# A change to a kernel

A Trainium2 kernel in raw Bass. Each change is traced through the code before it is run; then its result is given, and at the end why.

## The inputs

From the reference program:

~~~python
D_MODEL = 1024
BATCH = 1
SEQ = 1024
DEPTH = 1
GRID_W = 64
CTX_LEN = 256
RET_HEADS = 4
RET_DV = D_MODEL // (2 * RET_HEADS)
RET_DK = RET_DV // 2
HG_HEADS = 4
HG_DV = D_MODEL // (2 * HG_HEADS)
HG_DK = HG_DV
RET_QK_W = RET_HEADS * RET_DK
RET_V_W = RET_HEADS * RET_DV
HG_K_W = HG_HEADS * HG_DK
HG_V_W = HG_HEADS * HG_DV
PROJ_WIDTHS = (RET_QK_W, RET_QK_W, RET_V_W, RET_V_W, HG_K_W, HG_K_W, HG_K_W, HG_V_W, HG_V_W)
PROJ_W = sum(PROJ_WIDTHS)
CHUNK = 64
ROPE_BASE = 10000.0
EPS = 1e-6
N_EXPERTS = 32
TOP_K = 4
D_FF = D_MODEL
SWIGLU_LIMIT = 7.0
SWIGLU_ALPHA = 1.702
MOE_BLOCK = 128
kernel_name = "hybrid_retention_hgrn2_moe_dit"
_drawn_inputs = setup_inputs
def setup_inputs(seed: int = 0) -> dict:
    key = jax.random.key(seed)
    ks = jax.random.split(key, 20)
    f32 = jnp.float32
    sd = D_MODEL ** -0.5
    nrm = lambda k, s: jax.random.normal(k, s, f32)
    return {
        "x": nrm(ks[0], (BATCH, SEQ, D_MODEL)),
        "c": nrm(ks[1], (BATCH, D_MODEL)),
        "ctx": nrm(ks[2], (BATCH, CTX_LEN, D_MODEL)),
        "c_ctx": nrm(ks[3], (D_MODEL,)),
        "w_ada": nrm(ks[4], (DEPTH, D_MODEL, 6 * D_MODEL)) * sd,
        "b_ada": nrm(ks[5], (DEPTH, 6 * D_MODEL)) * 0.02,
        "norm_mix_w": 1.0 + 0.02 * nrm(ks[6], (DEPTH, D_MODEL)),
        "norm_ffn_w": 1.0 + 0.02 * nrm(ks[7], (DEPTH, D_MODEL)),
        "w_in": nrm(ks[8], (DEPTH, D_MODEL, PROJ_W)) * sd,
        "w_out": nrm(ks[9], (DEPTH, D_MODEL, D_MODEL)) * sd,
        "hg_lb": nrm(ks[10], (DEPTH + 1, 2, HG_K_W)) * 0.5,
        "hg_norm_w": 1.0 + 0.02 * nrm(ks[11], (DEPTH, HG_DV)),
        "router_w": nrm(ks[12], (DEPTH, D_MODEL, N_EXPERTS)) * sd,
        "router_b": nrm(ks[13], (DEPTH, N_EXPERTS)) * 0.01,
        "w1": nrm(ks[14], (DEPTH, N_EXPERTS, D_MODEL, 2 * D_FF)) * sd,
        "b1": nrm(ks[15], (DEPTH, N_EXPERTS, 2 * D_FF)) * 0.02,
        "w2": nrm(ks[16], (DEPTH, N_EXPERTS, D_FF, D_MODEL)) * (D_FF ** -0.5),
        "b2": nrm(ks[17], (DEPTH, N_EXPERTS, D_MODEL)) * 0.02,
        "norm_final_w": 1.0 + 0.02 * nrm(ks[18], (D_MODEL,)),
    }
def setup_inputs(seed=0):
    import zlib
    import numpy as np
    out = dict(_drawn_inputs(seed))
    spreads = {}
    factors = {'hg_lb': 2.714,
     'hg_norm_w': 2.982,
     'router_b': 2.855,
     'b1': 6.587,
     'b2': 8.0,
     'norm_final_w': 2.874}
    for name, (base, spread) in spreads.items():
        noise = np.random.default_rng([zlib.crc32(name.encode()), seed]).standard_normal(out[name].shape)
        drawn = base * np.exp(spread * noise) if base else spread * noise
        out[name] = jnp.asarray(drawn.astype(out[name].dtype))
    for name, factor in factors.items():
        out[name] = (out[name] * factor).astype(out[name].dtype)
    return out
~~~

## The kernel

This version passes the check below. Parts that the changes do not touch are left out, as marked.

~~~python
from contextlib import ExitStack
from itertools import accumulate
import numpy as np
import concourse.bass as bass
from concourse import mybir
F32 = mybir.dt.float32
F32R = mybir.dt.float32r
U32 = mybir.dt.uint32
I32 = mybir.dt.int32
ALU = mybir.AluOpType
ACT = mybir.ActivationFunctionType
AX = mybir.AxisListType
P = 128
# ... lines 14 to 16 left out
CT, LT = CTX // P, SEQ // P
NT = CT + LT
N = CTX + SEQ
HEADS = 4
# ... lines 21 to 35 left out
FINE = LEVELS[2:]
EARLY = 6
O_RQ, O_RK, O_RV, O_RG, O_HQ, O_ZF, O_ZB, O_HV, O_HG = 0, 256, 512, 1024, 1536, 2048, 2560, 3072, 3584
def constants():
    p = np.arange(P)
    f = np.float32
    out = {"ident": np.eye(P, dtype=f)}
# ... lines 43 to 72 left out
    def __init__(self, engine, sem, base=0):
        self.engine, self.sem, self.base, self.n = engine, sem, base, 0
# ... lines 75 to 78 left out
    def wait(self, n=None):
# ... lines 80 to 83 left out
class Machine:
# ... lines 85 to 92 left out
    def ps(self, name, shape=(P, 512), dt=F32):
# ... lines 94 to 106 left out
def modulate(nc, m, dram, keep):
    with ExitStack() as ctx:
# ... lines 109 to 124 left out
        tp = [t.ps(f"tp{i}") for i in range(TURNS)]
        pa = t.ps("pa")
        pr = [t.ps(f"pr{i}") for i in range(4)]
# ... lines 128 to 150 left out
        ident = keep["ident"]
        block = ctx.enter_context(nc.Block())
        @block.sync
        def _(sp):
            sp.dma_start(ident[:], dram["ident"]).then_inc(keep["const_in"], 16)
# ... lines 156 to 176 left out
        def _(act):
# ... lines 178 to 202 left out
        def _(v):
# ... lines 204 to 248 left out
        def _(pe):
            pe.wait_ge(keep["const_in"], 16)
            pe.wait_ge(c_in, 80)
            pe.transpose(pa[:, 64:104], rows[0:40, :], ident[0:40, 0:40]).then_inc(cols_turned, 1)
# ... lines 253 to 257 left out
            def turn(i):
                pe.wait_ge(normed, i + 1)
                for b in range(2):
# ... lines 261 to 263 left out
                    for k in range(4):
                        tt = pe.transpose(tp[n % TURNS][:, k * P:(k + 1) * P], xt[:, i, (4 * b + k) * P:(4 * b + k + 1) * P], ident[:])
# ... lines 266 to 282 left out
            for j in range(16):
                tt = pe.transpose(pa[:, 2 * j:2 * j + 2], adar[0:2, j // 4, j % 4 * P:(j % 4 + 1) * P], ident[0:2, 0:2])
# ... lines 285 to 292 left out
def hgrn2(nc, m, dram, keep):
    with ExitStack() as ctx:
        t = Machine(nc, ctx).stage(keep)
        HT = LT // 2
        HALF_TILE = LEVELS[0]
        HN = HT * P
        NL = len(LEVELS)
        DIFF = 8 * (NL - 1)
        NF, FB = len(FINE), 2 * FINE[0]
# ... lines 302 to 305 left out
        slots, slots_r, uT, ulo, uhi, ident = keep["slots"], keep["slots_r"], keep["uT"], keep["uT_r"], keep["uhi"], keep["ident"]
# ... lines 307 to 320 left out
        wk_at = nc.sbuf_base
        wk = t.sb("h_wk", [P, NL + 1, HN])
        wq_at = nc.sbuf_base
        wq = t.sb("h_wq", [P, NL, HN])
        first_at = nc.sbuf_base
        state = [t.sb(f"h_state{d}", [P, LT + 1, P]) for d in range(2)]
        keyB.append([t.sb(f"h_keyB1{d}", [P, HN]) for d in range(2)])
        cumB.append([t.sb(f"h_cumB1{d}", [P, HN]) for d in range(2)])
        first_pad = t.sb("h_pad", [P, PAIR])
        first_end = nc.sbuf_base
        st = [t.sb(f"h_st{i}", [P, P]) for i in range(2)]
        picked = t.sb("h_picked", [P, NF, FB])
        middle = t.sb("h_middle", [P, 2, 2, LT])
        near = [t.sb(f"h_near{i}", [P, FB]) for i in range(2)]
        val = t.sb("h_val", [P, NT, P])
        total = t.sb("h_total", [P, 2, NT])
        sq = t.sb("h_sq", [P, P])
        ms = t.sb("h_ms", [P, LT])
        eps = t.sb("h_eps", [P, 1])
        bound = t.sb("h_bound", [P, HEADS, 2, 3])
        far = t.sb("h_far", [P, P])
        masks = t.sb("h_masks", [P, NF, FB])
        nw = t.sb("h_nw", [P, P])
        qdec = [slots[2][:, d * SEQ:(d + 1) * SEQ] for d in range(2)]
        q = slots[3][:, 0:SEQ]
        gate = slots[3][:, SEQ:].rearrange("p (i n) -> p i n", n=P)
        gate_row = slots[3][:, SEQ:]
        vhi = [at(f"h_vhi{i}", WSLOT, wk_at + 4 * WSLOT * i) for i in range(2)]
        vout = [at(f"h_vout{i}", 512, wq_at + 4 * 512 * i, F32) for i in range(4)]
        g_raw = [at("h_graw", WSLOT, first_at, F32), slots[0]]
        g_lo = [at("h_glo", WSLOT, first_at), slots_r[0]]
        g_hi = [at("h_ghi", WSLOT, first_at + 4 * WSLOT), slots_r[1]]
        gout = [at(f"h_gout{i}", PAIR, first_at + 8 * WSLOT + 4 * PAIR * i, F32) for i in range(2)]
        assert first_at + 8 * WSLOT + 8 * PAIR <= first_end and early_at + 8 * WSLOT <= wk_at
        W, w_in = keep["h_W"], keep["h_w_in"]
        Wlo = [slots_r[0][:, i * D:(i + 1) * D].rearrange("p (k n) -> p k n", k=KT) for i in range(2)]
        Whi = [slots_r[1][:, i * D:(i + 1) * D].rearrange("p (k n) -> p k n", k=KT) for i in range(2)]
        pj = [t.ps(f"h_pj{i}") for i in range(2)]
        ps = [t.ps(f"h_ps{i}") for i in range(4)]
# ... lines 360 to 365 stand in the diff
        picked st_ready o_done squared root_ready o_ready early_high early_low rows_done rows_taken""".split()
        S = {x: t.sem("h_" + x) for x in names}
        v_out = [t.sem(f"h_v_out{i}") for i in range(4)]
        g_out = [t.sem(f"h_g_out{i}") for i in range(2)]
        gw_in = [t.sem(f"h_gw_in{i}") for i in range(2)]
        RNG = [(0, CTX), (CTX, CTX + 512), (CTX + 512, N)]
        assert nc.sbuf_base <= keep["rqk_at"]
        block = ctx.enter_context(nc.Block())
        def chunk_used(e, n):
            h, i = divmod(n, 3)
            sem, count = (("z_done", 6 * h + 3), ("z_done", 6 * h + 6), ("q_done", 2 * h + 2))[i]
            e.wait_ge(S[sem], count)
        def values_out(e):
            for i in range(4):
                e.wait_ge(v_out[i], 16 * ((NT - i + 3) // 4))
        def gates_out(e, n):
            for i in range(2):
                e.wait_ge(g_out[i], 16 * (n // 2))
        def group(h, i):
            return i if h == 0 else LT + GROUPS * h + i
        def group_read(e, n):
            if GROUPS <= n < GROUPS + LT:
                e.wait_ge(S["g_copied"], LT + n - GROUPS + 1)
                return
            h, i = divmod(n if n < GROUPS else n - LT, GROUPS)
            if i < 6:
                e.wait_ge(S["z_copied"], 6 * h + i + 1)
            else:
                e.wait_ge(S["q_ready"], 2 * h + i - 5)
        def pieces(x, h, d):
            a, b = (keyA, keyB) if x == "key" else (cumA, cumB)
            return (a[d][:], slice(0, AN)), (b[h % 2][d][:], slice(AN, N))
        def latent(x, h, d, half):
            a, b = (keyA, keyB) if x == "key" else (cumA, cumB)
            return b[h % 2][d][:] if half else a[d][:, CTX:]
        def gate_sigmoid(h):
            return last_sig[:] if h == HEADS - 1 else kdec[1][:, 0:SEQ]
        def gate_bank(x):
            return ps[x % 4] if x < LT else pj[x % 2]
# ... lines 405 to 407 left out
        def _(sp):
# ... lines 409 to 475 left out
        def _(pe):
            def values(x, which):
                tok = slice(x * P, (x + 1) * P)
                out = ps[x % 4]
# ... lines 480 to 493 left out
            def turned_products(h, i, chunk, a, z):
# ... lines 495 to 500 left out
                out = pj[n % 2][:, 0:z - a]
# ... lines 502 to 529 left out
            def early_rows(x):
                if x < 2:
                    pe.wait_ge(S["q_ready"], 2 * HEADS - 1 + x)
# ... lines 533 to 535 left out
                out = pj[x % 2]
# ... lines 537 to 544 left out
            def turn_keys(h, n):
# ... lines 546 to 552 left out
                for i in range(min(4, NT - 4 * g)):
                    c = 4 * g + i
                    tt = pe.transpose(tb[n % 2][:, i * P:(i + 1) * P], kdec[d][:, c * P:(c + 1) * P], ident[:])
                tt.then_inc(S["turned"], 1)
            def updates(h):
                pe.wait_ge(S["picked"], 2 * LT * h)
# ... lines 559 to 564 left out
                    for i in range(min(4, NT - 4 * g)):
                        c = 4 * g + i
                        mm = pe.matmul(ups[n][:, i * P:(i + 1) * P], ktok[d][:, c, :], val[:, c, :], start=True, stop=True)
                    mm.then_inc(S["u_done"], 1)
            def scores(h, j):
                half, i = divmod(j, HT)
                out = ps[j % 4]
                if j >= 4:
                    pe.wait_ge(S["picked"], 2 * (LT * h + j - 3))
                elif j == 0:
                    pe.wait_ge(S["states"], 2 * (LT + 1) * h + LT + 1)
                elif j == 3:
                    pe.wait_ge(S["states"], 2 * (LT + 1) * (h + 1))
                if i == 0:
                    pe.wait_ge(S["lev_ready"], 2 * h + half + 1)
                pe.matmul(out[:, 0:P], wk[:, NL, i * P:(i + 1) * P], q[:, j * P:(j + 1) * P], start=True, stop=True)
                for l, hl in enumerate(LEVELS[:2]):
                    for a in range(0, P, 2 * hl):
                        for key_at, query_at in ((a, a + hl), (a + hl, a)):
                            pe.matmul(out[key_at:key_at + hl, query_at:query_at + hl], wk[:, l, i * P + key_at:i * P + key_at + hl],
                                      wq[:, l, i * P + query_at:i * P + query_at + hl], start=True, stop=True)
                for r in range(NF):
                    for a in range(0, P, FB):
                        c = slice(i * P + a, i * P + a + FB)
                        mm = pe.matmul(out[a:a + FB, P + r * FB:P + (r + 1) * FB], wk[:, r + 2, c], wq[:, r + 2, c], start=True, stop=True)
                mm.then_inc(S["s_done"], 1)
            def output(h, j):
                n = LT * h + j
                if j == 0:
                    pe.wait_ge(S["dec_ready"], 6 * h + 6)
                    pe.wait_ge(S["states"], 2 * (LT + 1) * (h + 1))
                pe.wait_ge(S["picked"], 2 * n + 1)
                pe.wait_ge(S["st_ready"], n + 1)
                if j == HT:
                    pe.wait_ge(S["o_ready"], LT * h + HT)
                at = slice((j % HT) * P, (j % HT + 1) * P)
                pe.matmul(po[:, at], st[j % 2][:], val[:, CT + j, :], start=True, stop=False)
                for d in range(2):
                    pe.matmul(po[:, at], qdec[d][:, j * P:(j + 1) * P], state[d][:, j, :], start=False, stop=False)
                for a in range(0, P, FB):
# ... lines 605 to 610 stand in the diff
            values(1, (2,))
            for x in range(2, NT):
                values(x, (0, 1, 2))
            for i in range(6):
                gates_of_keys(0, i)
            queries(0, 0)
            queries(0, 1)
            for x in range(6):
                output_gates(x)
            turn_keys(0, 0)
            turn_keys(0, 1)
            for n in range(2, 6):
                output_gates(4 + n)
                turn_keys(0, n)
            output_gates(10)
            output_gates(11)
            updates(0)
            for x in range(12, 2 * LT):
                output_gates(x)
            for h in range(HEADS):
                more = h + 1 < HEADS
# ... lines 632 to 637 stand in the diff
                else:
                    early_rows(EARLY_FIRST)
                output(h, HT - 1)
                if more:
                    for i in range(3 if h else 1, 6):
                        gates_of_keys(h + 1, i)
# ... lines 644 to 652 stand in the diff
                output(h, LT - 1)
# ... lines 654 to 665 stand in the diff
        def _(act):
            def high_rows(x):
                j = 0 if x < 2 else 1 if x < 6 else 2
                tok = slice(x * P, (x + 1) * P)
                act.wait_ge(keep["u_ready"], KT * (j + 1))
                act.activation(uhi[:, :, tok], uT[:, :, tok], ACT.Copy).then_inc(S["u_high"], 1)
            def high_values(half):
                act.wait_ge(keep["hv_w_in"][half], 16)
                act.activation(vhi[half][:], slots[2 + half][:], ACT.Copy).then_inc(S["vw_high"], 1)
            def high_chunk(n):
                act.wait_ge(w_in[n % 2], 16 * (n // 2 + 1))
                act.activation(Whi[n % 2], W[n % 2], ACT.Copy).then_inc(S["cw_high"], 1)
            def high_gates(pair):
                act.wait_ge(gw_in[pair], 16)
                act.activation(g_hi[pair][:], g_raw[pair][:], ACT.Copy).then_inc(S["gw_high"], 1)
            def high_early(half):
                act.wait_ge(keep["p_w_in"][half], 16)
                act.wait_ge(S["u_done"], 6 * HEADS)
                act.activation(early_hi[half][:], slots[half][:], ACT.Copy).then_inc(S["early_high"], 1)
            def value(x):
                act.wait_ge(S["v_done"], x + 1)
                if x >= 4:
                    act.wait_ge(v_out[x % 4], 16 * (x // 4))
                act.activation(vout[x % 4][:], ps[x % 4][:], ACT.Copy).then_inc(S["v_copied"], 1)
            def output_gate(x):
                act.wait_ge(S["g_done"], x + 1)
                if x >= 2:
                    act.wait_ge(g_out[x % 2], 16 * (x // 2))
                act.activation(gout[x % 2][:], gate_bank(x)[:, 0:PAIR], ACT.Copy).then_inc(S["g_copied"], 1)
            def copy_z(h, i):
                d, j = divmod(i, 3)
                a, z = RNG[j]
                act.wait_ge(S["z_done"], 6 * h + i + 1)
                if j < 2 and h:
                    act.wait_ge(S["lev_ready"], 2 * h - 1)
                elif h >= 2:
                    act.wait_ge(S["lev_ready"], 2 * h - 2)
                to = keyA[d][:, a:z] if j < 2 else keyB[h % 2][d][:]
                act.activation(to, pj[i % 2][:, 0:z - a], ACT.Copy).then_inc(S["z_copied"], 1)
            def logs(h):
                for d in range(2):
                    act.wait_ge(S["z_copied"], 6 * h + 3 * d + 3)
                    for x, _ in pieces("key", h, d):
# ... lines 709 to 713 left out
                for d in range(2):
                    act.wait_ge(S["z_sig"], 4 * h + 2 * d + 2)
                    for (x, _), (to, _) in zip(pieces("key", h, d), pieces("cum", h, d)):
# ... lines 717 to 734 left out
            def query_sig(h, j):
                act.wait_ge(S["q_done"], 2 * h + j + 1)
                act.wait_ge(S["s_done"], LT * h)
                act.activation(q[:, j * 512:(j + 1) * 512], pj[j][:], ACT.Sigmoid).then_inc(S["q_sig"], 1)
# ... lines 739 to 753 left out
            def early_rows(x):
# ... lines 755 to 762 left out
                act.activation(keep["rqk"][:, row_of(x), :], pj[x % 2][:], ACT.Copy).then_inc(S["rows_taken"], 1)
            def first_level(h, half):
                act.wait_ge(S["s_done"], LT * h + half * HT)
# ... lines 766 to 771 left out
                for i in range(HT):
                    mf, mb = fwd[:, i, 0, HALF_TILE - 1:HALF_TILE], bwd[:, i, 1, 0:1]
                    act.activation(k4[:, i, 0], fwd[:, i, 0], ACT.Exp, scale=-1.0, bias=mf)
                    k = act.activation(k4[:, i, 1], bwd[:, i, 1], ACT.Exp, bias=middle[:, h % 2, 1, half * HT + i:half * HT + i + 1])
                k.then_inc(S["lev_exp"], 1)
                for i in range(HT):
                    mf, mb = fwd[:, i, 0, HALF_TILE - 1:HALF_TILE], bwd[:, i, 1, 0:1]
                    act.activation(q4[:, i, 0], bwd[:, i, 0], ACT.Exp, scale=-1.0, bias=mb)
                    k = act.activation(q4[:, i, 1], fwd[:, i, 1], ACT.Exp, bias=middle[:, h % 2, 0, half * HT + i:half * HT + i + 1])
# ... lines 781 to 789 left out
            def roots(h, half):
                act.wait_ge(S["o_done"], LT * h + (half + 1) * HT)
                act.wait_ge(S["o_ready"], LT * h)
                for j in range(half * HT, half * HT + HT):
                    if h or j:
                        act.wait_ge(S["squared"], LT * h + j)
                    act.activation(sq[:], po[:, (j % HT) * P:(j % HT + 1) * P], ACT.Square, accum_out=ms[:, j:j + 1]).then_inc(S["squared"], 1)
                act.wait_ge(S["squared"], LT * h + (half + 1) * HT)
                act.activation(ms[:, half * HT:(half + 1) * HT], ms[:, half * HT:(half + 1) * HT], ACT.Sqrt, scale=1.0 / P, bias=eps[:]).then_inc(S["root_ready"], 1)
# ... lines 799 to 883 left out
        def _(g):
# ... lines 885 to 894 left out
            def query_decays(h):
# ... lines 896 to 899 left out
                for half in range(2):
                    at = CTX + half * HN
                    g.tensor_tensor(c3(qdec[1][:, half * HN:(half + 1) * HN]), c3(cumb[:, at:at + HN])[:, :, P - 1:P].to_broadcast((P, HT, P)), c3(latent("cum", h, 1, half)), ALU.subtract).then_inc(S["pool_sub"], 1)
            def levels(h, half, which):
                g.wait_ge(S["s_done"], LT * h + half * HT)
# ... lines 905 to 935 left out
        def _(v):
# ... lines 937 to 958 left out
            def cumulate(h, d):
# ... lines 960 to 962 left out
                (a, _), (b, _) = pieces("cum", h, d)
# ... lines 964 to 966 left out
            def keys(h, d):
                v.wait_ge(S["logf"], 4 * h + 2 * d + 2)
                for x, _ in pieces("key", h, d):
                    v.tensor_scalar(x, x, bound[:, h, d, 2:3], bound[:, h, d, 1:2], ALU.mult, ALU.add).then_inc(S["keys_ready"], 1)
            def queries(h, j):
                v.wait_ge(S["q_sig"], 2 * h + j + 1)
                at = slice(j * 512, (j + 1) * 512)
                v.tensor_tensor(q[:, at], pj[j][:], q[:, at], ALU.mult).then_inc(S["q_ready"], 1)
            def middles(h, d):
# ... lines 976 to 979 left out
                for half in range(2):
                    c = latent("cum", h, d, half).rearrange("p (i n) -> p i n", n=P)[:, :, HALF_TILE - 1 + d]
                    v.tensor_scalar(middle[:, h % 2, d, half * HT:(half + 1) * HT], c, -1.0, None, ALU.mult).then_inc(S["middles"], 1)
# ... lines 983 to 988 left out
            def decayed_queries(h, d):
                v.wait_ge(S["exped"], 6 * h + 5 + d)
                v.wait_ge(S["q_ready"], 2 * h + 2)
                v.tensor_tensor(qdec[d], qdec[d], q, ALU.mult).then_inc(S["dec_ready"], 1)
            def level(h, half, l):
# ... lines 994 to 996 left out
                if l == 0:
                    v.wait_ge(S["s_done"], LT * h + half * HT)
# ... lines 999 to 1007 left out
            def states(h, d):
# ... lines 1009 to 1014 left out
                U = lambda i: ups[3 * d + i // 4][:, (i % 4) * P:(i % 4 + 1) * P]
# ... lines 1016 to 1023 left out
            def pick(h, j):
# ... lines 1025 to 1030 left out
                v.tensor_tensor(st[j % 2][:], ps[j % 4][:, 0:P], far[:], ALU.mult).then_inc(S["picked"], 1)
                v.tensor_tensor(picked[:], ps[j % 4][:, P:P + NF * FB].rearrange("p (r n) -> p r n", r=NF), masks[:], ALU.mult).then_inc(S["picked"], 1)
                v.wait_ge(S["picked"], 2 * n + 2)
                v.tensor_reduce(near[j % 2][:], picked[:].rearrange("p r n -> p n r"), AX.X, ALU.add).then_inc(S["st_ready"], 1)
            def finish(h, half):
                sl = slice(half * HT, half * HT + HT)
# ... lines 1037 to 1039 left out
                for j in range(half * HT, half * HT + HT):
                    v.scalar_tensor_tensor(gate[:, j, :], po[:, (j % HT) * P:(j % HT + 1) * P], ms[:, j:j + 1], gate[:, j, :], ALU.mult, ALU.mult).then_inc(S["o_ready"], 1)
# ... lines 1042 to 1062 left out
            for h in range(-1, HEADS):
                now, more = h >= 0, h + 1 < HEADS
                if now:
# ... lines 1066 to 1077 left out
                    pick(h, HT)
                if more:
                    cumulate(h + 1, 0)
                if now:
                    pick(h, HT + 1)
                    pick(h, HT + 2)
# ... lines 1084 to 1087 left out
                if now:
                    pick(h, HT + 3)
# ... lines 1090 to 1122 left out
def project_retention(nc, m, dram, keep):
    with ExitStack() as ctx:
# ... lines 1125 to 1136 left out
        pb = [t.ps(f"p_pb{i}") for i in range(4)]
        prow = t.ps("p_row")
        names = "w_high w_low done taken zeroed row_set ada_added row_summed row_ready row_out b_in trig_in g_sig turned_part turned".split()
        S = {x: t.sem("p_" + x) for x in names}
        w_in = keep["p_w_in"]
        JOBS = [(keep["rqk"], 0, NT - EARLY), (keep["rv"], 0, NT), (keep["rg"], CT, NT)]
        BASE = [0, NT - EARLY, 2 * NT - EARLY, 2 * NT - EARLY + LT]
        sc = keep["silu"]
        acc = keep["rg"][:].rearrange("p i n -> p (i n)")
        LANDS = 4
        land = [keep["rv"][:].rearrange("p i n -> p (i n)")[:, (i + 1) * D:(i + 2) * D] for i in range(LANDS)]
        ada_in = [t.sem(f"p_ada_in{i}") for i in range(LANDS)]
        CHUNKS = 4 * KT
        assert nc.sbuf_base <= keep["ret_top"]
        block = ctx.enter_context(nc.Block())
        @block.sync
        def _(sp):
            wa = dram["w_ada"][0].rearrange("(p k) n -> p k n", k=KT)
            def load_ada(n):
                k, c = divmod(n, 4)
                if n >= LANDS:
                    sp.wait_ge(S["ada_added"], n - LANDS + 1)
                sp.dma_start(land[n % LANDS], wa[:, k, (2 + c) * D:(3 + c) * D]).then_inc(ada_in[n % LANDS], 16)
            for n in range(LANDS):
                load_ada(n)
            sp.dma_start(adarow[:], dram["b_ada"][0, 2 * D:].rearrange("(r n) -> r n", n=512)).then_inc(S["b_in"], 16)
            for half in range(2):
                if half:
                    sp.wait_ge(keep["merged_out"], 16 * HEADS)
                load_row_weights(sp, dram, keep, 1, half)
            sp.dma_start(cos[:].rearrange("p a b -> p (a b)"), dram["cos"]).then_inc(S["trig_in"], 16)
            sp.dma_start(sin[:].rearrange("p a b -> p (a b)"), dram["sin"]).then_inc(S["trig_in"], 16)
            sp.dma_start(keep["dcol"][:], dram["retcols"]).then_inc(keep["decay_in"], 16)
            sp.dma_start(keep["decay"][:], dram["retdecay"]).then_inc(keep["decay_in"], 16)
            for n in range(LANDS, CHUNKS):
                load_ada(n)
            sp.wait_ge(S["done"], BASE[1])
            for half in range(2):
                load_row_weights(sp, dram, keep, 2, half)
            sp.wait_ge(S["row_ready"], 1)
            sp.dma_start(dram["ada_rows"][0].rearrange("(r n) -> r n", n=512), adarow[:]).then_inc(S["row_out"], 16)
            sp.wait_ge(S["row_out"], 16)
        @block.gpsimd
        def _(g):
# ... lines 1181 to 1186 stand in the diff
                    if n == 1 and i == 6:
                        pe.wait_ge(S["row_set"], 1)
                        pe.wait_ge(S["ada_added"], CHUNKS)
                        for j in range(KT):
                            mm = pe.matmul(prow[0:KT, :], row_of[:, j, :], acc[:, j * 512:(j + 1) * 512], start=(j == 0), stop=(j == KT - 1))
                        mm.then_inc(S["row_summed"], 1)
                    out = pb[x % 4]
                    if x >= 4:
                        pe.wait_ge(S["taken"], x - 3)
# ... lines 1196 to 1201 stand in the diff
                        pe.matmul(out[:], uhi[:, k, tok], slots_r[s][:, w], start=False, stop=False)
                        mm = pe.matmul(out[:], ulo[:, k, tok], whi[s][:, w], start=False, stop=(k == KT - 1))
                    mm.then_inc(S["done"], 1)
        @block.scalar
        def _(act):
            def high(n, half):
                i = (2 * n + half) % SLOTS
                act.wait_ge(w_in[i], 16 * ((2 * n + half) // SLOTS + 1))
                act.activation(whi[i][:], slots[i][:], ACT.Copy).then_inc(S["w_high"], 1)
            for n, (to, first, end) in enumerate(JOBS):
                if n == 2:
                    act.wait_ge(S["row_summed"], 1)
                for i in range(first, end):
                    x = BASE[n] + i - first
                    if n == 1 and i == 2:
                        act.wait_ge(S["ada_added"], CHUNKS)
                    if n + 1 < len(JOBS) and i - first in (2, 3):
                        high(n + 1, i - first - 2)
                    act.wait_ge(S["done"], x + 1)
                    if n < 2:
                        act.activation(to[:, i - first, :], pb[x % 4][:], ACT.Copy).then_inc(S["taken"], 1)
                    else:
                        act.activation(to[:, i - first, :], pb[x % 4][:], ACT.Sigmoid).then_inc(S["g_sig"], 1)
        @block.vector
        def _(v):
            def low(n, half):
                i = (2 * n + half) % SLOTS
                v.wait_ge(S["w_high"], 2 * (n - 1) + half + 1)
                v.tensor_tensor(slots_r[i][:], slots[i][:], whi[i][:].bitcast(F32), ALU.subtract).then_inc(S["w_low"], 1)
            def add_ada(n):
                k, c = divmod(n, 4)
                a = acc[:, c * D:(c + 1) * D]
                v.wait_ge(ada_in[n % LANDS], 16 * (n // LANDS + 1))
                if k == 0:
                    v.tensor_scalar(a, land[n % LANDS], sc[:, 0, k:k + 1], None, ALU.mult).then_inc(S["ada_added"], 1)
                else:
                    v.wait_ge(S["ada_added"], n - 3)
                    v.scalar_tensor_tensor(a, land[n % LANDS], sc[:, 0, k:k + 1], a, ALU.mult, ALU.add).then_inc(S["ada_added"], 1)
            v.memset(row_of[:], 0.0).then_inc(S["zeroed"], 1)
# ... lines 1241 to 1243 left out
            for i in range(1, NT):
                if i in (4, 5):
                    low(1, i - 4)
                for _ in range(3):
# ... lines 1248 to 1253 left out
            v.tensor_tensor(adarow[:], prow[0:KT, :], adarow[:], ALU.add).then_inc(S["row_ready"], 1)
# ... lines 1255 to 1280 left out
def retention(nc, m, dram, keep):
    with ExitStack() as ctx:
# ... lines 1283 to 1295 left out
        tb = [t.ps(f"r_tb{i}") for i in range(2)]
        pu = [t.ps(f"r_pu{i}") for i in range(3)]
        ps = t.ps("r_ps")
        po = [t.ps(f"r_po{i}") for i in range(2)]
        names = """eps_set dve kd_ready qd_ready qk_turned qd_turned qT_ready kT_ready qdT_ready
        u_done states_ready s_done st_ready o_done squared root_ready inverted o_ready""".split()
        S = {x: t.sem("r_" + x) for x in names}
        o = keep["ret_o"]
        ident = keep["ident"]
        both = lambda h: rqk[:, CT:, h * P:(h + 1) * P]
# ... lines 1306 to 1308 left out
        def _(sp):
# ... lines 1310 to 1312 left out
        @block.tensor
        def _(pe):
            def turn_qk(h):
                pe.wait_ge(S["qdT_ready"], 2 * h)
                for g in range(2):
                    for i in range(4):
                        tt = pe.transpose(tb[g][:, i * P:(i + 1) * P], rqk[:, CT + 4 * g + i, h * P:(h + 1) * P], ident[:])
                    tt.then_inc(S["qk_turned"], 1)
            def turn_qd(h):
                pe.wait_ge(S["qd_ready"], h + 1)
                for g in range(2):
                    pe.wait_ge(S["qT_ready"], 2 * h + g + 1)
                    pe.wait_ge(S["kT_ready"], 2 * h + g + 1)
                    for i in range(4):
                        tt = pe.transpose(tb[g][:, i * P:(i + 1) * P], qd[h % 2][:, 4 * g + i, :], ident[:])
                    tt.then_inc(S["qd_turned"], 1)
            def updates(h):
                pe.wait_ge(S["kd_ready"], h + 1)
                if h:
                    pe.wait_ge(S["states_ready"], h)
                for g in range(3):
                    for i in range(4 if g < 2 else 2):
                        mm = pe.matmul(pu[g][:, i * P:(i + 1) * P], kd[h % 2][:, 4 * g + i, :], rv[:, 4 * g + i, h * P:(h + 1) * P], start=True, stop=True)
                    mm.then_inc(S["u_done"], 1)
            def scores(h, g):
                pe.wait_ge(S["qT_ready"], 2 * h + g + 1)
                pe.wait_ge(S["kT_ready"], 2 * h + g + 1)
                if h or g:
                    pe.wait_ge(S["st_ready"], 2 * h + g)
                for i in range(4):
                    mm = pe.matmul(ps[:, i * P:(i + 1) * P], kT[h % 2][:, 4 * g + i, :], qT[h % 2][:, 4 * g + i, :], start=True, stop=True)
                mm.then_inc(S["s_done"], 1)
            def outputs(h, g):
                pe.wait_ge(S["states_ready"], h + 1)
                pe.wait_ge(S["qdT_ready"], 2 * h + g + 1)
                pe.wait_ge(S["st_ready"], 2 * h + g + 1)
                if h:
                    pe.wait_ge(S["o_ready"], (h - 1) * LT + 4 * g + 4)
                for i in range(4):
                    j = 4 * g + i
# ... lines 1353 to 1367 stand in the diff
                if more:
                    scores(h + 1, 0)
                    turn_qd(h + 1)
        @block.gpsimd
        def _(g):
            t.clear_stale(g)
        @block.scalar
        def _(act):
            def decayed_keys(h):
                if h >= 2:
                    act.wait_ge(S["u_done"], 3 * (h - 1))
                for b in range(2):
                    d = dcol[:, h, 2 + b:3 + b]
                    act.activation(kd[h % 2][:, 0:CT, b * RDK:(b + 1) * RDK], rqk[:, 0:CT, (HEADS + h) * RDK:(HEADS + h + 1) * RDK], ACT.Copy, scale=d)
                    x = act.activation(kd[h % 2][:, CT:, b * RDK:(b + 1) * RDK], both(h)[:, :, RDK:], ACT.Copy, scale=d)
                x.then_inc(S["kd_ready"], 1)
            def decayed_queries(h):
                if h >= 2:
                    act.wait_ge(S["qd_turned"], 2 * (h - 1))
                for b in range(2):
                    x = act.activation(qd[h % 2][:, :, b * RDK:(b + 1) * RDK], both(h)[:, :, 0:RDK], ACT.Copy, scale=dcol[:, h, b:b + 1])
                x.then_inc(S["qd_ready"], 1)
            def turned_qk(h):
                for g in range(2):
                    act.wait_ge(S["qk_turned"], 2 * h + g + 1)
                    if h >= 2:
                        act.wait_ge(S["s_done"], 2 * (h - 1))
                    act.activation(qT[h % 2][:, 4 * g:4 * g + 4, :], tb[g][0:RDK, :].rearrange("p (i n) -> p i n", i=4), ACT.Copy).then_inc(S["qT_ready"], 1)
                    act.activation(kT[h % 2][:, 4 * g:4 * g + 4, :], tb[g][RDK:, :].rearrange("p (i n) -> p i n", i=4), ACT.Copy).then_inc(S["kT_ready"], 1)
            def turned_qd(h):
                for g in range(2):
                    act.wait_ge(S["qd_turned"], 2 * h + g + 1)
                    if h >= 2:
                        act.wait_ge(S["o_done"], 2 * (h - 1))
                    act.activation(qdT[h % 2][:, 4 * g:4 * g + 4, :], tb[g][:].rearrange("p (i n) -> p i n", i=4), ACT.Copy).then_inc(S["qdT_ready"], 1)
            def roots(h, g):
                act.wait_ge(S["o_done"], 2 * h + g + 1)
                if h >= 2:
                    act.wait_ge(S["o_ready"], (h - 1) * LT)
                for i in range(4):
# ... lines 1408 to 1410 left out
                    act.activation(sq[:], po[g][:, i * P:(i + 1) * P], ACT.Square, accum_out=ms[h % 2][:, j:j + 1]).then_inc(S["squared"], 1)
# ... lines 1412 to 1435 left out
        def _(v):
            c = Steps(v, S["dve"])
            def states(h):
# ... lines 1439 to 1442 left out
                U = lambda b, i: pu[i // 4][b * RDK:(b + 1) * RDK, (i % 4) * P:(i % 4 + 1) * P]
# ... lines 1444 to 1455 left out
            def masked(h, g):
# ... lines 1457 to 1459 left out
                v.tensor_tensor(st[h % 2][:, 4 * g:4 * g + 4, :], ps[:].rearrange("p (i n) -> p i n", i=4), decay[:, h].unsqueeze(1).to_broadcast((P, 4, P)), ALU.mult).then_inc(S["st_ready"], 1)
            def finish(h, g):
# ... lines 1462 to 1465 left out
                for j in range(4 * g, 4 * g + 4):
                    v.scalar_tensor_tensor(o[:, h, j, :], po[g][:, (j % 4) * P:(j % 4 + 1) * P], ms[h % 2][:, j:j + 1], gate[:, j, h * P:(h + 1) * P], ALU.mult, ALU.mult).then_inc(S["o_ready"], 1)
# ... lines 1468 to 1478 left out
def route(nc, m, dram, keep):
    with ExitStack() as ctx:
# ... lines 1481 to 1487 left out
        earlier = t.sb("o_earlier", [P, P])
# ... lines 1489 to 1522 left out
        tb = [t.ps(f"o_tb{i}") for i in range(2)]
        py = [t.ps(f"o_py{j}", [P, 2, 512]) for j in range(2)]
        pl, pp = t.ps("o_pl"), t.ps("o_pp")
# ... lines 1526 to 1529 left out
        S = {n: t.sem("o_" + n) for n in names}
        v_out, sum_out = ([t.sem(f"o_{n}{j}") for j in range(2)] for n in ("v_out", "sum_out"))
        x_in = [t.sem(f"o_x_in{j}") for j in range(XS)]
        ident = keep["ident"]
# ... lines 1534 to 1540 left out
        def _(sp):
# ... lines 1542 to 1578 left out
        def _(pe):
            def turn_merged(i):
# ... lines 1581 to 1584 left out
                for n in range(2):
                    for k in range(4):
                        src = keep["ret_o"][:, k, i, :] if n == 0 else keep["hg_o"][:, i, k * P:(k + 1) * P]
                        tt = pe.transpose(tb[n][:, k * P:(k + 1) * P], src, ident[:])
                    tt.then_inc(S["m_turned"], 1)
            def project_out(i):
                if i >= 2:
                    pe.wait_ge(S["h_ready"], i - 1)
                for k in range(KT):
# ... lines 1594 to 1596 left out
                        pe.wait_ge(S["mlo_ready"], 2 * i + k // 4 + 1)
                    if i == 0 and k % 2 == 0:
                        pe.wait_ge(S["wlo_made"], k // 2 + 1)
                    for n in range(2):
                        w = slice(k % 2 * D + n * 512, k % 2 * D + (n + 1) * 512)
                        out = py[i % 2][:, n, :]
                        pe.matmul(out, mhi[i % 2][:, k, :], whi[k // 2][:, w], start=(k == 0), stop=False)
                        pe.matmul(out, mhi[i % 2][:, k, :], wlo[k // 2][:, w], start=False, stop=False)
                        mm = pe.matmul(out, mlo[i % 2][:, k, :], whi[k // 2][:, w], start=False, stop=(k == KT - 1))
                mm.then_inc(S["y_done"], 1)
            def project_last(i):
                pe.wait_ge(S["h_ready"], i - 1)
                for n in range(2):
                    for k in range(KT):
                        if (n, k) == (1, 0):
                            places(i - 2)
                        if n == 0 and k % 4 == 0:
                            pe.wait_ge(S["mlo_ready"], 2 * i + k // 4 + 1)
                        w = slice(k % 2 * D + n * 512, k % 2 * D + (n + 1) * 512)
                        out = py[i % 2][:, n, :]
                        pe.matmul(out, mhi[i % 2][:, k, :], whi[k // 2][:, w], start=(k == 0), stop=False)
                        pe.matmul(out, mhi[i % 2][:, k, :], wlo[k // 2][:, w], start=False, stop=False)
                        mm = pe.matmul(out, mlo[i % 2][:, k, :], whi[k // 2][:, w], start=False, stop=(k == KT - 1))
                    mm.then_inc(S["y_done"], 1)
            def logits(i):
                pe.wait_ge(S["v_ready"], i + 1)
                pe.wait_ge(S["mlo_ready"], 2 * min(LT, i + 3))
                for n in range(2):
                    for k in range(4):
                        tt = pe.transpose(tb[n][:, k * P:(k + 1) * P], vv[i % 2][:, (4 * n + k) * P:(4 * n + k + 1) * P], ident[:])
                    tt.then_inc(S["v_turned"], 1)
                pe.wait_ge(S["lg_ready"], i)
                for k in range(KT):
                    if k % 4 == 0:
                        pe.wait_ge(S["vT_ready"], 2 * i + k // 4 + 1)
                    mm = pe.matmul(pl[:, 0:NE], vT[:, k, :], rw[:, k, :], start=(k == 0), stop=(k == KT - 1))
                mm.then_inc(S["logits_done"], 1)
            def places(i):
                pe.wait_ge(S["sel_ready"], i + 1)
# ... lines 1636 to 1647 stand in the diff
                else:
                    project_last(i)
                if i == 0:
                    pe.wait_ge(S["rw_in"], 16)
                    pe.wait_ge(S["late_in"], 16)
                    pe.wait_ge(S["set"], 2)
                if i >= 1:
                    logits(i - 1)
            pe.wait_ge(S["h_ready"], LT - 1)
            keep_warm(7)
            places(LT - 2)
            keep_warm(8)
            logits(LT - 1)
            places(LT - 1)
            pe.wait_ge(S["seen_ready"], 1 + LT)
            pe.wait_ge(S["lg_ready"], LT)
            pe.matmul(pl[0:NE, 0:1], seen[:, LT, :], ones[:, 0:1], start=True, stop=True).then_inc(S["counted"], 1)
            pe.wait_ge(S["unit_step"], 1)
            pe.matmul(pl[0:NE, 0:1], earlier[0:NE, 0:NE], n_parts[:], start=True, stop=True).then_inc(S["counted"], 1)
            pe.wait_ge(S["unit_step"], 2)
            pe.matmul(pl[0:1, 0:4 * UNITS], ones[0:NE, 0:1], units[:].rearrange("e a u -> e (a u)"), start=True, stop=True).then_inc(S["counted"], 1)
            pe.wait_ge(S["b1_in"], 16)
            for i in range(4):
                tt = pe.transpose(tb[0][:, i * P:(i + 1) * P], b1rows[:, i, :], ident[:])
            tt.then_inc(S["b1_turned"], 1)
        @block.scalar
        def _(act):
            def high_rows(i):
                for n in range(2):
                    act.wait_ge(S["m_turned"], 2 * i + n + 1)
                    act.activation(mhi[i % 2][:, 4 * n:4 * n + 4, :], tb[n][:].rearrange("p (k n) -> p k n", k=4), ACT.Copy).then_inc(S["mhi_ready"], 1)
            def root(i):
                act.wait_ge(S["h_ready"], i + 1)
                if i:
                    act.wait_ge(S["squared"], i)
                act.activation(sq[:], h_[i % 2][:], ACT.Square, accum_out=ms[i % 2][:]).then_inc(S["squared"], 1)
                act.wait_ge(S["squared"], i + 1)
                act.activation(ms[i % 2][:], ms[i % 2][:], ACT.Sqrt, scale=1.0 / D, bias=eps[:]).then_inc(S["root_ready"], 1)
            def exponents(i):
# ... lines 1687 to 1723 left out
        def _(v):
# ... lines 1725 to 1730 left out
            def residual(i):
# ... lines 1732 to 1736 left out
                c.link(v.tensor_tensor(h[:], py[i % 2][:].rearrange("p a n -> p (a n)"), g1[:], ALU.mult))
                v.tensor_tensor(h[:], h[:], x[i % XS][:], ALU.add).then_inc(S["h_ready"], 1)
            def residual_last(i):
# ... lines 1740 to 1742 left out
                for n in range(2):
                    at = slice(n * 512, (n + 1) * 512)
                    v.wait_ge(S["y_done"], i + n + 1)
                    c.link(v.tensor_tensor(h[:, at], py[i % 2][:, n, :], g1[:, at], ALU.mult))
# ... lines 1747 to 1861 left out
        def _(g):
# ... lines 1863 to 1877 left out
        keep[name] = nc.alloc_sbuf_tensor_at(name, [P, tiles, HEADS * P], F32, offset=at)
    for name, shape in (("decay", [P, HEADS, P]), ("dcol", [P, HEADS, 5])):
        at -= -(-4 * shape[1] * shape[2] // 32) * 32
        keep[name] = nc.alloc_sbuf_tensor_at(name, shape, F32, offset=at)
# ... lines 1882 to 1903 left out
def experts(nc, m, dram, keep):
    with ExitStack() as ctx:
# ... lines 1906 to 1926 left out
        acc = [t.ps(f"e_acc{i}", [P, NB, 512]) for i in range(3)]
        tb = [t.ps(f"e_tb{i}") for i in range(2)]
# ... lines 1929 to 1931 left out
        S = {n: t.sem("e_" + n) for n in names}
        gath = [t.sem(f"e_gath{i}") for i in range(NB)]
        ident, U, own = keep["ident"], keep["units"], keep["own"]
# ... lines 1935 to 1954 left out
        def _(sp):
# ... lines 1956 to 1979 left out
        def _(g):
# ... lines 1981 to 2027 left out
        def _(pe):
            n_units = units_of(pe)
            def turn(src, at, bank):
                for k in range(4):
                    tt = pe.transpose(tb[bank][:, k * P:(k + 1) * P], src[:, (4 * at + k) * P:(4 * at + k + 1) * P], ident[:])
                return tt
            def keep_warm(n):
                for _ in range(n):
                    pe.matmul(acc[0][:, 0, 0:P], ident[:], ident[:], start=True, stop=True)
            keep_warm(24)
# ... lines 2038 to 2040 left out
            keep_warm(8)
# ... lines 2042 to 2141 left out
        def _(act):
# ... lines 2143 to 2153 left out
            with act.Fori(0, n_units) as u:
                cnt = count_of(act, u)
                base = u * GROUPS + FIRST
                def body(nb):
# ... lines 2158 to 2171 left out
                    act.activation(spark[:], ident[0:1, 0:1], ACT.Sigmoid).then_inc(S["a_passed"], 1)
# ... lines 2173 to 2195 left out
        def _(v):
# ... lines 2197 to 2312 left out
def finish(nc, m, dram, keep):
    with ExitStack() as ctx:
# ... lines 2315 to 2324 left out
        def _(sp):
# ... lines 2326 to 2332 left out
        def _(act):
# ... lines 2334 to 2342 left out
        def _(v):
# ... lines 2344 to 2353 left out
def build(nc, dram, stages=99):
    with ExitStack() as ctx:
# ... lines 2356 to 2364 left out
        keep = dict(
# ... lines 2366 to 2369 left out
            ident=m.sb("ident", [P, P]), const_in=m.sem("const_in"),
# ... lines 2371 to 2412 left out
~~~

## The check

Each version is built for the chip and then run in the instruction-level simulator with its race detector on. The run must end, and the outputs must be finite and agree with the reference within bounds. A version can fail by a data race, a semaphore race, a deadlock, NaN or inf, wrong values, a read of memory that it has not written, or a refusal by the build. The simulator fills memory that was never written with NaN and refuses most reads of bytes that still belong to an earlier tile.

## Change 1, to the kernel above

~~~diff
--- before.py
+++ after.py
@@ -360,6 +360,7 @@
         po = t.ps("h_po")
         tb = [t.ps("h_tb"), po]
         ups = ps + tb
+        SPARE = P + NF * FB
         names = """const_in dve eps_set bounds u_high u_low vw_high vw_low v_done v_copied val_in cw_high cw_low z_done z_copied z_sig logf
         q_done q_sig q_ready gw_high gw_low g_done g_copied g_in g_sig gate_part gate_ready
         cumulated middles keys_ready pool_sub exped totals dec_ready turned ktok_ready u_done states lev_sum lev_sub lev_exp lev_mul lev_ready s_done
@@ -605,6 +606,9 @@
                     b = slice(a, a + FB)
                     mm = pe.matmul(po[b, at], near[j % 2][b, :], val[b, CT + j, :], start=False, stop=True)
                 mm.then_inc(S["o_done"], 1)
+            def keep_warm(n):
+                for _ in range(n):
+                    pe.matmul(ps[2][:, SPARE:SPARE + P], ident[:], ident[:], start=True, stop=True)
             values(0, (0, 1))
             values(1, (0, 1))
             values(0, (2,))
@@ -632,6 +636,8 @@
                 for j in range(HT):
                     scores(h, j)
                     if j:
+                        if j == 1:
+                            keep_warm(4 if h else 20)
                         output(h, j - 1)
                 if more:
                     gates_of_keys(h + 1, 2 if h else 0)
@@ -644,9 +650,12 @@
                 else:
                     for x in range(EARLY_FIRST + 1, EARLY):
                         early_rows(x)
+                keep_warm(8)
                 for j in range(HT, LT):
                     scores(h, j)
                     if j > HT:
+                        if j == HT + 1:
+                            keep_warm(7)
                         output(h, j - 1)
                 if more:
                     queries(h + 1, 0)
@@ -654,12 +663,15 @@
                 if more:
                     queries(h + 1, 1)
                     for n in range(6):
+                        if n in (2, 4):
+                            keep_warm(10)
                         turn_keys(h + 1, n)
                     updates(h + 1)
                     if h + 2 < HEADS:
                         gates_of_keys(h + 2, 0)
                         gates_of_keys(h + 2, 1)
                     else:
+                        keep_warm(30)
                         for x in range(EARLY_FIRST):
                             early_rows(x)
         @block.scalar
@@ -1181,6 +1193,10 @@
             t.clear_stale(g)
         @block.tensor
         def _(pe):
+            def keep_warm(n):
+                for _ in range(n):
+                    pe.matmul(prow[:, 0:P], keep["ident"][:], keep["ident"][:], start=True, stop=True)
+            keep_warm(18)
             for n, (_, first, end) in enumerate(JOBS):
                 for i in range(first, end):
                     x = BASE[n] + i - first
@@ -1196,6 +1212,8 @@
                     for k in range(KT):
                         s = (2 * n + k // KH) % SLOTS
                         if n and i == first and k % KH == 0:
+                            if n == 1:
+                                keep_warm(6)
                             pe.wait_ge(S["w_low"], 2 * (n - 1) + k // KH + 1)
                         tok, w = slice(i * P, (i + 1) * P), slice(k % KH * 512, (k % KH + 1) * 512)
                         pe.matmul(out[:], uhi[:, k, tok], whi[s][:, w], start=(k == 0), stop=False)
@@ -1353,15 +1371,23 @@
                     pe.matmul(po[g][:, i * P:(i + 1) * P], qdT[h % 2][:, j, :], state[h % 2][:, j, :], start=True, stop=False)
                     mm = pe.matmul(po[g][:, i * P:(i + 1) * P], st[h % 2][:, j, :], rv[:, CT + j, h * P:(h + 1) * P], start=False, stop=True)
                 mm.then_inc(S["o_done"], 1)
+            def keep_warm(n):
+                for _ in range(n):
+                    pe.matmul(pu[2][:, 2 * P:3 * P], ident[:], ident[:], start=True, stop=True)
+            keep_warm(6)
             turn_qk(0)
+            keep_warm(10)
             updates(0)
             scores(0, 0)
             turn_qd(0)
             for h in range(HEADS):
                 more = h + 1 < HEADS
                 if more:
+                    keep_warm(5)
                     turn_qk(h + 1)
                     updates(h + 1)
+                else:
+                    keep_warm(8)
                 scores(h, 1)
                 outputs(h, 0)
                 outputs(h, 1)
@@ -1636,12 +1662,15 @@
                 pe.wait_ge(S["seen_ready"], i + 1)
                 pe.matmul(pp[:, i * NE:(i + 1) * NE], earlier[:], sel[:, i, :], start=True, stop=False)
                 pe.matmul(pp[:, i * NE:(i + 1) * NE], ones[:], seen[:, i, :], start=False, stop=True).then_inc(S["placed_done"], 1)
-            def keep_warm(n):
+            def keep_warm(n, bank=LT % 2):
                 for _ in range(n):
-                    pe.matmul(py[LT % 2][:, 0, 0:P], ident[:], ident[:], start=True, stop=True)
+                    pe.matmul(py[bank][:, 0, 0:P], ident[:], ident[:], start=True, stop=True)
+            keep_warm(12, 1)
             turn_merged(0)
             for i in range(LT):
                 if i + 1 < LT:
+                    if i == 0:
+                        keep_warm(14, 1)
                     turn_merged(i + 1)
                 if i < LT - 1:
                     project_out(i)
~~~

### Trace

1. The diff, hunk by hunk.
- hgrn2 names: `SPARE = P + NF * FB`, a column offset.
- hgrn2 PE: `keep_warm(n)` writes `ps[2][:, SPARE:SPARE + P]` from `ident`.
- hgrn2 main loop, first half: 20 or 4 of them after `scores(h, 1)`.
- hgrn2 second half: 8 before `scores(h, HT)`, 7 after `scores(h, HT + 1)`.
- hgrn2 tail: 10 before `turn_keys(h + 1, 2)` and again before `turn_keys(h + 1, 4)`; 30 after `updates(h + 1)` in the `else` of `h + 2 < HEADS`.
- project_retention: `keep_warm` into `prow[:, 0:P]`, 18 at the start, 6 before the first `w_low` wait of job 1.
- retention: `keep_warm` into `pu[2][:, 2 * P:3 * P]`; 6, 10, then per head 5 before `turn_qk(h + 1)` or 8 on the last head.
- route: `keep_warm` gains `bank`; 12 and 14 into `py[1][:, 0, 0:P]` at the start.
No semaphore is added or moved.

2. Legality and size. The operands are `ident` [128,128] F32 in SBUF and the output is 128 fp32 columns in PSUM, which TensorE may write. `LEVELS` is in lines left out. For a `FINE` of 16, 8, 4, 2, 1 with `FB` 32, `SPARE` is 128 + 160 = 288 and the end is 416, inside 512. If `LEVELS` differed the sum would change, but `pick` already reads up to `P + NF * FB`, and nothing printed puts that above 384. `ident` is loaded in modulate under `const_in`, on which that PE block waits, so it is written before every later stage. `keep["ident"]` is the name used in project_retention, and retention and route bind `ident` locally.

3. hgrn2, `j == 1`, h = 0. Who last read `ps[2]`? `ups = ps + tb`, so `ps[2]` is `ups[2]`, group 2 of direction 0, read by `states` through `U`. `scores(h, 0)` waits `pe.wait_ge(S["states"], 2 * (LT + 1) * h + LT + 1)`; with LT = 8 that is 9 of 18 for h = 0, apparently all of direction 0. The order in which `states` counts is left out; within `scores` only `j == 3` asks for the full 18. The dummies issue before `scores(h, 2)`, so no score is lost.

4. hgrn2, `keep_warm(8)` before `scores(h, 4)`. Could `pick(h, 2)` still be reading `ps[2]`? `output(h, 3)` stands before it and waits `picked` ≥ 2(8h + 3) + 1. Each pick gives two increments, so both of tile 2's reads are complete. This line closes it. `keep_warm(7)` after `scores(h, 5)` meets the same free bank, and `scores(h, 6)` comes afterwards with its own wait.

5. hgrn2 tail, `n in (2, 4)`. `output(h, 7)` waited `picked` ≥ 2(8h + 7) + 1, so tile 6, the last user of `ps[2]`, has been read. `turn_keys` works in `tb`, and `updates` has not yet been issued. Free.

6. hgrn2, `keep_warm(30)`. It runs when `h + 1 < HEADS` and not `h + 2 < HEADS`, that is h = 2. The statement before it is `updates(3)`. That writes `ups[2][:, i * P:(i + 1) * P]` for i = 0, 1 (NT = 10, so the third group has two chunks), columns 0:256 of `ps[2]`, and increments `u_done`. VectorE's `states(3, 0)` then reads `U(8)`, `U(9)` = `ups[2]` columns 0:256. What holds PE back? Nothing printed: `keep_warm` has no wait, and `updates` ends in an increment. The next PE wait on `states` is in `scores(3, 0)`, after the dummies and `early_rows`.

7. Is a disjoint column range enough there? The dummies write columns 288:416 and the readers take 0:256, both on all four quadrants of one 2 KiB bank. The Trainium skill's PSUM page says that a TensorE write and a VectorE read in one bank and quadrant collide even at disjoint columns, raise `PSUM_COLLISION` and spoil the read; the guard must be by bank, not by address. So `SPARE` separates bytes but not the bank. Written bits are no further concern: the update groups are single `start=True, stop=True` matmuls with nothing left to accumulate.

8. Does timing save it? The first update banks are complete before the last. The scan over `U(0)` to `U(9)` is a chain of VectorE steps, and the 30 dummies follow the sixth group at once. Nothing orders the reads of `U(8)`, `U(9)` against them. The middle of `states` is left out, so the exact instant is unknown; the missing order is not.

9. project_retention, `prow`. The readers printed are the `row_ready` add and what follows, all after `row_summed`, which comes at `n == 1 and i == 6`. The 18 issue first of all, the 6 at job 1's first tile, before i = 6. The row sum starts with `start=(j == 0)`, overwriting rows 0:KT. No open accumulation in `prow` spans a dummy: its eight matmuls are consecutive, and the open chains of `out` lie in `pb`. At `n == 1`, `i == first`, `k % KH == 0`, the dummies may fall between matmuls of a `pb` group, which is another bank. Closed.

10. retention, start. The 6 and the 10 precede `updates(0)`, so `pu[2]` has no reader in this stage yet.

11. retention, h = 0, `keep_warm(5)`. Before it PE issued `updates(0)`, `scores(0, 0)`, `turn_qd(0)`. `updates(0)` put chunks 8 and 9 in `pu[2]` columns 0:256. `states(0)` on VectorE reads them by `pu[i // 4][b * RDK:(b + 1) * RDK, ...]`. PE's waits since are on `qT_ready`, `kT_ready`, `qd_ready`, `qdT_ready`: ScalarE copies only. The first `states_ready` wait comes in `updates(1)`, after the dummies. So five writes to columns 256:384 of that bank are unordered with the VectorE reads.

12. Later heads. At h = 1, `outputs(0, ·)` waited only `states_ready` ≥ 1, which covers `states(0)`; `updates(1)` was issued before it, and `states(1)` is not covered. At h = 3 the `keep_warm(8)` stands likewise after `updates(3)` with `outputs(2, ·)` having asked for 3, not 4. The pattern of step 6 therefore repeats on every head.

13. route. `py[1]` is first used by `project_out(1)`, which follows both new calls (12 before `turn_merged(0)`, 14 before `turn_merged(1)`), and its first reader waits `y_done`. The default `bank=LT % 2` = 0 leaves the older calls as they were. Closed.

14. Weighing. No semaphore count changes, so deadlock is not in view; no useful byte is overwritten, so values would stand if the columns alone mattered. What remains is PE writing `ps[2]` in hgrn2 (h = 2) and `pu[2]` in retention while VectorE may read the same bank, with no wait between. The hgrn2 place is met first. The forecast is a data race in the form of a PSUM bank conflict; the doubt is whether the checker judges by bank or by bytes, since the byte ranges are disjoint.

Verdict before the run: it fails with a data race (chance of passing: 36 in 100).

### Result

The version failed with a data race.

~~~text
PsumBankConflict: PSUM bank conflict (core 0): DVE READ(h_ps2) and the earlier PE WRITE(h_ps2) both use PSUM bank 4, partitions 0-31, and nothing orders them: the earlier instruction is PE instruction #2654 and engine DVE is only synchronized with PE instructions through #2624.
Prior Instruction I-3428 :  PE Matmult out=[dt.float32@h_ps2_set+288:[[512, 128], [1, 128]]] in=[dt.float32@ident_set:[[128, 128], [1, 128]], dt.float32@ident_set:[[128, 128], [1, 128]]] start_tensor_calc=True stop_tensor_calc=True tile_size=(128, 128) tile_position=(0, 0) 
Current Instruction I-5926 : DVE TensorScalarPtr wait:S[h_states]>=62 out=[dt.float32@h_state0_set+896:[[1152, 128], [1, 128]]] in=[dt.float32@h_state0_set+768:[[1152, 128], [1, 128]], dt.float32@h_total_set+8:[[20, 128], [1, 1]], dt.float32@h_ps2_set:[[512, 128], [1, 128]]] op0=AluOpType.mult reverse0=False op1=AluOpType.add reverse1=False apply_transpose=False is_tensor_scalar_addr=False is_scalar_tensor_tensor=True is_tensor_tensor_scan=False negate_second_output=False  update:S[h_states]++1
~~~

## Trying a fix

Step 6 found it: PE #2654 less #2624 leaves the 30 dummies, unseen by the DVE read of `h_ps2` waiting `states` >= 62. Moving them before `updates(h + 1)` puts them ahead of `u_done`; steps 11 and 12's `pu[2]` dummies need `states_ready` >= h + 1.

~~~diff
--- before.py
+++ after.py
@@ -667,4 +667,6 @@
                             keep_warm(10)
                         turn_keys(h + 1, n)
+                    if h + 2 == HEADS:
+                        keep_warm(30)
                     updates(h + 1)
                     if h + 2 < HEADS:
@@ -672,5 +674,4 @@
                         gates_of_keys(h + 2, 1)
                     else:
-                        keep_warm(30)
                         for x in range(EARLY_FIRST):
                             early_rows(x)
@@ -1384,10 +1385,12 @@
                 more = h + 1 < HEADS
                 if more:
+                    turn_qk(h + 1)
+                    pe.wait_ge(S["states_ready"], h + 1)
                     keep_warm(5)
-                    turn_qk(h + 1)
                     updates(h + 1)
-                else:
+                scores(h, 1)
+                if not more:
+                    pe.wait_ge(S["states_ready"], h + 1)
                     keep_warm(8)
-                scores(h, 1)
                 outputs(h, 0)
                 outputs(h, 1)
~~~

Before `updates(3)`, `ps[2]` was last read by pick(2, 6), covered by the `picked` >= 47 wait in `output(2, 7)`; later readers wait for `u_done`. In retention each added wait repeats the one that `updates(h + 1)` or `outputs(h, 0)` makes next, so no new deadlock is possible, and the reads of `pu[2]` are counted. The remaining risk is a bank conflict in left-out lines of a later stage, which the first failure hid; it looks small. Chance of passing: 90 in 100.

The patched version passed the check.

The run confirms that the reported conflict is gone; the patched version was not run on a chip. It cures the fault: the 30 dummies now come before `updates(3)`, though none are left between it and `early_rows`. The bursts of 5 and 8 move later behind waits; no run tested that hunk alone.

"next" is loose for `updates(h + 1)`, which waits for `kd_ready` first. That `states` waits for `u_done`, and that `states_ready` rises only after the last read of `pu[2]`, stand in left-out lines.

## Why change 1 failed

The deciding rule, from the Trainium skill's PSUM page, is that two engines need an order per bank and quadrant, not per byte. Before the change PE wrote nothing to `ps[2]` between `updates(3)` and `scores(3, 2)`, and `scores(3, 0)` had waited for `states` at 63.

On a chip such an overlap can end in error 1004 with mostly wrong data read; whether these two would overlap was not run.

The trace in hindsight. The forecast was right. Steps 6 and 7 decided it: no wait between the dummies and `states`, and a shared bank despite `SPARE`.

Step 6, "`states(3, 0)` then reads `U(8)`, `U(9)`", and step 8, "The scan over `U(0)` to `U(9)`": the message puts chunk 8 at the ninth of direction 0's LT + 1 = 9 counts, so it likely ends at `U(8)`.

Step 2 guessed the left-out `LEVELS`; the message confirms offset 288. The doubt over banks against bytes is settled: banks. Steps 3 and 8 rested on the left-out middle of `states`. Step 1 puts project_retention's 6 before the first `w_low` wait of job 1 alone; `k % KH == 0` holds at the start of each half, so a burst of 6 stands before both waits.

The second place, retention's `pu[2]` in steps 11 and 12, was not reached by the failing run, and the patched version changes it together with the first, so no run proves it a fault. Step 11 wrongly lists `qdT_ready`: between `updates(0)` and the 5 dummies PE waits only on `qT_ready`, `kT_ready` and `qd_ready`. Step 12 weighs only `states_ready`: `outputs(0, 1)` and `scores(1, 0)` also wait for `st_ready` at 2, and whether VectorE runs `states(1)` before that count is left out, so "repeats on every head" is unsupported.

To carry over. When filler matmuls are added to a PSUM tile, look for a wait that orders them against every read or write by another engine in the same bank and quadrant; unused columns of that bank give no protection.
